# A change to a kernel

A Trainium2 kernel in raw Bass. Each change is traced through the code before it is run; then its result is given, and at the end why.

## The inputs

From the reference program:

~~~python
D_MODEL = 1024
BATCH = 1
SEQ = 512
DEPTH = 2
HEAD_DIM = 64
N_HEADS_A = 8
N_HEADS_B = 8
N_KV_HEADS_B = 2
DILATED_BRANCHES = ((128, 1), (512, 4), (2048, 16))
WINDOW_B = 128
REL_BUCKETS = 32
REL_MAX_DIST = 1024
N_REL_HEADS = N_HEADS_A + N_HEADS_B
D_ATTN_IN = (3 * N_HEADS_A + N_HEADS_B + 2 * N_KV_HEADS_B) * HEAD_DIM
D_ATTN_OUT = (N_HEADS_A + N_HEADS_B) * HEAD_DIM
RWKV_HEAD = 64
RWKV_HEADS = D_MODEL // RWKV_HEAD
DECAY_LORA = 64
AAA_LORA = 64
GATE_LORA = 128
D_FF = 4 * D_MODEL
N_ATTN_LAYERS = (DEPTH + 1) // 2
N_RWKV_LAYERS = DEPTH // 2
NORM_EPS = 1e-6
GN_EPS = 64e-5
NEG_INF = -1e30
F32 = jnp.float32
DEPTH_2 = 1
PLE_DIM = 256
S5_WIDTH = 512
S5_GROUP = 16
S5_GROUPS = S5_WIDTH // S5_GROUP
S5_STATE = 64
S5_DT_MIN = 1e-3
S5_DT_MAX = 1e-1
LRU_WIDTH = 1280
LRU_HEADS = 10
LRU_HEAD_DIM = LRU_WIDTH // LRU_HEADS
LRU_C = 8.0
CONV_WIDTH = 4
IN_COLS = 2 * S5_WIDTH + 2 * LRU_WIDTH + 2 * D_MODEL
_drawn_inputs = setup_inputs
def setup_inputs(seed=0):
    out = dict(first_inputs(seed))
    for name, value in second_inputs(seed + 1).items():
        if name != "x":
            out[name + "_2"] = value
    return out
def setup_inputs(seed=0):
    import zlib
    import numpy as np
    out = dict(_drawn_inputs(seed))
    spreads = {}
    factors = {'attn_sink': 8.0,
     'rk_gn_b': 4.613,
     'rk_w1': 5.709,
     'rk_w2': 6.013,
     's5_a_re_2': 64.0,
     's5_a_im_2': 37.576,
     's5_log_dt_2': 45.056,
     's5_b_re_2': 52.864,
     's5_b_im_2': 54.632,
     's5_c_re_2': 52.768,
     's5_c_im_2': 51.952,
     'conv_b_2': 5.697,
     'lru_b_a_2': 44.761,
     'lru_b_x_2': 8.0,
     'g_post_2': 2.849}
    for name, (base, spread) in spreads.items():
        noise = np.random.default_rng([zlib.crc32(name.encode()), seed]).standard_normal(out[name].shape)
        drawn = base * np.exp(spread * noise) if base else spread * noise
        out[name] = __import__('jax').numpy.asarray(drawn.astype(out[name].dtype))
    for name, factor in factors.items():
        out[name] = (out[name] * factor).astype(out[name].dtype)
    return out
~~~

## The kernel

This version passes the check below. Parts that the changes do not touch are left out, as marked.

~~~python
from contextlib import ExitStack
import numpy as np
import concourse.bass as bass
from concourse import mybir
P = 128
SEQ = 512
D = 1024
DT = D // P
FF = 4 * D
FT = FF // P
HEAD = 64
NORM_EPS = 1e-6
# ... lines 13 to 15 left out
UPB = 8
RING = 4
AHEAD = 2
BLOCK = UPB * P
CH = 64
NCH = SEQ // CH
LEVELS = 6
S5W, S5G, S5N = 512, 32, 64
ST = S5G * S5N // P
XT = S5W // P
LRUW = 1280
LT = LRUW // P
CONV = 4
# ... lines 29 to 52 left out
def plan():
    first_block, first_tile, last_tile, split_count = {}, {}, [], []
    tile = split = 0
    for name, n, k in DENSE:
        first_block[name], first_tile[name] = len(last_tile), tile
        units = n * k
        for b in range(-(-units // UPB)):
            last = min(units, (b + 1) * UPB) - 1
# ... lines 61 to 66 left out
SHAPE = {name: (n, k) for name, n, k in DENSE}
# ... lines 68 to 79 left out
for _name, _n in [("norm_g", 8 * DT), ("mu_prev", 6 * DT), ("mu_next", 6 * DT), ("k_k", DT), ("k_a", DT),
# ... lines 81 to 83 left out
                  ("sink", 16)]:
    COLS[_name] = _at
    _at += _n
# ... lines 87 to 95 stand in the diff
def constants():
    c = np.zeros((P, NCONST), np.float32)
    def put(name, a):
        c[:, CONSTS[name]:CONSTS[name] + a.shape[1]] = a
    heads = np.kron(np.eye(P // HEAD), np.ones((HEAD, HEAD)))
    put("mean", np.full((P, P), 1.0 / D))
# ... lines 102 to 107 stand in the diff
    def both(m):
        return np.concatenate([m, m], axis=0)
    def level(rows_first, l):
        w = 1 << l
        same = (row // (2 * w)) == (col // (2 * w))
        low, high = (row, col) if rows_first else (col, row)
        return same & (low // w % 2 == 0) & (high // w % 2 == 1)
    put("eye", both(np.eye(CH)))
# ... lines 116 to 122 stand in the diff
    d = np.arange(2 * SEQ) - (SEQ - 1)
    n = np.abs(d)
    nf = np.maximum(n, 1).astype(np.float32)
# ... lines 126 to 135 left out
def program(nc, t, out):
    ctx = ExitStack()
    with ctx:
# ... lines 139 to 141 left out
        def sem(name):
            if name not in sems:
                sems[name] = ctx.enter_context(nc.semaphore(name))
            return sems[name]
        def rounded(name, buf, width, first=0, dtype=F32R):
# ... lines 147 to 176 left out
        def bank(b, width=SEQ):
            return ps[:, b * SEQ:b * SEQ + width]
# ... lines 179 to 186 left out
        def const(name, i=0, width=P):
            return consts[:, CONSTS[name] + i * width:CONSTS[name] + (i + 1) * width]
        def square_tile(n, x):
            return u_tile(x) if n % 2 else sq[:, x % 2 * SEQ:(x % 2 + 1) * SEQ]
        def of_head(a, e):
            return a[e * HEAD:(e + 1) * HEAD, :]
        def chunks(a):
            return a.rearrange("p (c s) -> p c s", c=NCH)
        def mask(name, i):
            return const(name, i, CH).unsqueeze(1).to_broadcast([P, NCH, CH])
# ... lines 197 to 199 left out
        def derived(at, n=1):
# ... lines 201 to 247 left out
        FEATURES, SCORES = ["al", "ro", "ka", "be", "kd", "g"], ["L", "Ma", "Mb", "Mr", "T", "TT", "LM"]
        feats = [[{name: spare.pop(0) for name in FEATURES} for _ in range(2)] for _ in range(2)]
        R = [{name: spare.pop(0) for name in SCORES} for _ in range(2)]
# ... lines 251 to 256 left out
        v_alone = [sq[:, e * SEQ:(e + 1) * SEQ] for e in range(2)]
        v_st = R[1]["TT"]
        w_alone, u_alone, *s_alone = [[[alone_b[d][e][:, k * CH:(k + 1) * CH] for e in range(2)] for d in range(2)]
                                      for k in range(4)]
        p_end = [[take(NCH) for _ in range(2)] for _ in range(2)]
# ... lines 262 to 270 left out
        def unit(u_, m, c):
            n, d = u_
            return n(2 * m, d * m + c)
        def by_scores(u_, c):
            n, d = u_
            return n(15, 8 * d + c)
# ... lines 277 to 393 left out
        def _(pe):
# ... lines 395 to 437 left out
                    nc.tensor.matmul(bank(7), const("mean"), square_tile(n, x),
                                     start=x == 0, stop=x == DT - 1).then_inc(sem("sq_used"), 1)
# ... lines 440 to 528 left out
                nc.tensor.matmul(bank(6 + x % 2), const("head_sum"), sq[:, x % 2 * SEQ:(x % 2 + 1) * SEQ],
                                 start=True, stop=True).then_inc(sem("kk_summed"), 1)
# ... lines 531 to 540 left out
            def each(out, a, alone):
                pe.nop(nofuse=True)
                for c in range(NCH):
                    for e in range(2):
# ... lines 545 to 556 stand in the diff
                for at in range(0, SEQ, P):
                    mm = nc.tensor.transpose(out[:, at:at + P], a[:, at:at + P], const("ident"))
                return mm
            def level_product(out, a, pad, l, h):
                pe.nop(nofuse=True)
                of = pad.rearrange("p (e m b h w) -> p e m b h w", e=2, m=NCH, h=2, w=1 << l)
                for m in range(NCH):
                    rows, block = slice(m % 2 * CH, (m % 2 + 1) * CH), slice(m // 2 * P, (m // 2 + 1) * P)
                    to = out[rows, block].rearrange("p (e b h w) -> p e b h w", e=2, h=2, w=1 << l)
                    mm = nc.tensor.matmul(to[:, :, :, h, :], a[:, m * CH:(m + 1) * CH], of[:, :, m, :, h, :],
                                          start=True, stop=True)
                return mm
            A, B, C, O = [[bank(4 * d + x) for d in range(2)] for x in range(4)]
            def hidden_out(f, step):
                n, d = f
                pe.wait_ge(sem("lora2_landed"), n(16, 16))
# ... lines 573 to 589 stand in the diff
            def slot(k, F, s, S, o, Q, f, o_freed):
                d = k[1] if k else 1 - s[1]
                r, q = R[d], 1 - d
                def chunk(j):
                    c = j if q == 0 else NCH - 1 - j
                    return slice(c * CH, (c + 1) * CH)
                def scan_w(j):
# ... lines 597 to 599 left out
                    if j == 0:
                        pe.wait_ge(sem("masked_v"), unit(s, 3, 3))
                        pe.wait_ge(sem("turned"), unit(s, 2, 2))
                        pe.wait_ge(sem("v_turned"), s[0](1, 1))
                    else:
                        pe.wait_ge(sem("state_ready"), unit(s, 7, j))
                    pe.nop(nofuse=True)
                    for e in range(2):
                        rows = slice(e * HEAD, (e + 1) * HEAD)
                        if j == 0:
                            mm = nc.tensor.matmul(A[q][rows, 0:CH], R[q]["Ma"][:, at], v_alone[e][:, at],
                                                  start=True, stop=True)
                        else:
# ... lines 613 to 626 stand in the diff
                    at = chunk(j)
                    if j == 0:
                        pe.wait_ge(sem("t_updated"), unit(s, 5, 5))
                    pe.wait_ge(sem("w_taken"), unit(s, 8, j + 1))
                    pe.nop(nofuse=True)
                    for e in range(2):
# ... lines 633 to 664 stand in the diff
                        for e in range(2):
                            nc.tensor.matmul(A[q][e * HEAD:(e + 1) * HEAD, 0:CH], R[q]["Ma"][:, nxt], v_alone[e][:, nxt],
                                             start=True, stop=False)
                def level_x(l):
                    if not k:
                        return
# ... lines 671 to 677 stand in the diff
                    level_product(A[d], r["LM"], r["T_pad"], l, new_columns(d)).then_inc(sem("x_ready"), 1)
                def level_t(l):
                    if not k:
# ... lines 681 to 686 stand in the diff
                        return
                    pe.wait_ge(sem("t_updated"), unit(k, 5, l))
                    turned_blocks(C[d], r["T"]).then_inc(sem("tt_ready"), 1)
                scan_w(0)
                if k:
# ... lines 692 to 731 stand in the diff
                    scan_u(l + 2)
                    level_t(l)
# ... lines 734 to 758 stand in the diff
                slot((n, 1), G[1], (n, 0), G[0], (prev, 1) if prev else None, H[1], (nxt, 0) if nxt else None, None)
            first, last = (lambda per, c=0: c), (lambda per, c=0: (DT - 1) * per + c)
            hidden_out((first, 0), 0)
            for step in (1, 2):
                pe.wait_ge(sem("z_taken"), step)
                hidden_out((first, 0), step)
            pe.wait_ge(sem("z_taken"), 3)
            over_pairs(pe, pair)
# ... lines 767 to 775 stand in the diff
            mlp(1, 6)
            mean_square(8)
            def s5_in(p):
# ... lines 779 to 783 left out
                for x in range(2):
                    for j in (2 * p, 2 * p + 1):
                        m, rows = j // 4, slice(j % 4 * 32, j % 4 * 32 + 32)
                        mm = nc.tensor.matmul(bank(2 + 2 * (j % 2) + x), s5b[rows, (2 * m + x) * P:(2 * m + x + 1) * P],
                                              tile(s5x, m)[rows, :], start=True, stop=True)
                mm.then_inc(sem("s5_in"), 1)
            def s5_out(p):
# ... lines 791 to 794 left out
                for n in range(4):
                    for j in (2 * p, 2 * p + 1):
                        rows = slice(j % 4 * 32, j % 4 * 32 + 32)
# ... lines 798 to 800 left out
                        mm = nc.tensor.matmul(bank(6 + m % 2)[rows, :], w, v, start=n == 0, stop=n == 3)
# ... lines 802 to 834 left out
        def _(act):
# ... lines 836 to 851 left out
                nc.scalar.activation(rstd[:, :], bank(7), ACT.Sqrt, bias=const("eps", 0, 1)).then_inc(sem("rms_ready"), 1)
# ... lines 853 to 1011 left out
            for x in range(DT):
# ... lines 1013 to 1015 left out
                nc.scalar.activation(sq[:, x % 2 * SEQ:(x % 2 + 1) * SEQ], tile(kTr, x), ACT.Square,
                                     scale=col("k_k", x)).then_inc(sem("kk_squared"), 1)
# ... lines 1018 to 1022 left out
            def alone(dst, src, name):
                for e in range(2):
                    ins = nc.scalar.activation(of_head(dst[e], e), of_head(src, e), ACT.Copy)
                ins.then_inc(sem(name), 1)
            act.wait_ge(sem("alone_zeroed"), 10)
            def decay_in(f, F):
                n, d = f
                act.wait_ge(sem("z_ready"), unit(f, 3, 1))
                nc.scalar.activation(F["al"], bank(4 * (1 - d) + 3), ACT.Sigmoid, bias=pair_col("w0", n, d)
                                     ).then_inc(sem("z_taken"), 1)
            def rate_in(f, F):
                n, d = f
                act.wait_ge(sem("z_ready"), unit(f, 3, 2))
                nc.scalar.activation(F["be"], bank(4 * (1 - d) + 3), ACT.Sigmoid, bias=pair_col("a0", n, d)
                                     ).then_inc(sem("z_taken"), 1)
            def gate_in(f, F):
                act.wait_ge(sem("z_ready"), unit(f, 3, 3))
                nc.scalar.activation(F["g"], bank(4 * (1 - f[1]) + 3), ACT.Copy).then_inc(sem("z_taken"), 1)
            def decays(f, F):
                act.wait_ge(sem("decay_summed"), unit(f, 1, 1))
                nc.scalar.activation(F["ka"], F["ro"], ACT.Exp, scale=DECAY).then_inc(sem("decays_ready"), 1)
                nc.scalar.activation(F["al"], F["al"], ACT.Exp, scale=-DECAY).then_inc(sem("decays_ready"), 1)
                act.wait_ge(sem("decays_ready"), unit(f, 3, 1))
                nc.scalar.activation(F["ro"], F["ro"], ACT.Exp, scale=-DECAY).then_inc(sem("decays_ready"), 1)
            def spread_al(f, F):
                act.wait_ge(sem("al_ready"), unit(f, 1, 1))
                alone(R[f[1]]["al_alone"], F["al"], "spread")
# ... lines 1050 to 1063 stand in the diff
                    if not s:
# ... lines 1065 to 1070 stand in the diff
                        ins = nc.scalar.activation(cut(of_head(r["X_pad"][:, p * SEQ:(p + 1) * SEQ], p), l, new_columns(d)),
                                                   cut(of_head(bank(4 * d), p), l, new_columns(d)), ACT.Copy)
                    ins.then_inc(sem("x_taken"), 1)
                def level_turn(l):
                    act.wait_ge(sem("tt_ready"), unit(k, 5, l + 1))
                    nc.scalar.activation(cut(r["TT"], l, 1 - new_columns(d)), cut(bank(4 * d + 2), l, 1 - new_columns(d)),
                                         ACT.Copy).then_inc(sem("tt_taken"), 1)
                scan_w(0)
# ... lines 1079 to 1143 stand in the diff
            mlp(1, 6)
            for b in range(AHEAD):
                split_high(FIRST_BLOCK["w_in"] + b)
# ... lines 1147 to 1149 left out
            for n, (name, x) in enumerate(IN_TILES):
# ... lines 1151 to 1154 left out
                if name == "s5x":
                    nc.scalar.activation(tile(s5x, x), src, ACT.Copy).then_inc(y_taken, 1)
                elif name == "lrux":
                    nc.scalar.activation(lrux[:, x * LPAD + CONV - 1:(x + 1) * LPAD], src, ACT.Copy).then_inc(y_taken, 1)
# ... lines 1159 to 1218 left out
        def _(dve):
            V_ = nc.vector
# ... lines 1221 to 1252 left out
            TT, TS, STT = V_.tensor_tensor, V_.tensor_scalar, V_.scalar_tensor_tensor
# ... lines 1254 to 1419 left out
            def decay_sums(f, F):
                d = f[1]
                dve.wait_ge(sem("z_taken"), unit(f, 3, 1))
                src, dst = (F["al"], F["ro"]) if d == 0 else (F["al"][:, ::-1], F["ro"][:, ::-1])
                V_.tensor_tensor_scan(dst, const("carry", 0, SEQ), src, 0.0, ALU.mult, ALU.add
                                      ).then_inc(sem("decay_scanned"), 1)
                dve.wait_ge(sem("decay_scanned"), unit(f, 1, 1))
                TT(F["al"], F["ro"], F["al"], ALU.subtract).then_inc(sem("decay_summed"), 1)
            def key_factor(f, F):
                n = f[0]
                dve.wait_ge(sem("z_taken"), unit(f, 3, 2))
                TS(F["kd"], F["be"], pair_col("k_a", n), der[:, bass.ds(n(1, OMKA), 1)], ALU.mult, ALU.add
                   ).then_inc(sem("kd_factor"), 1)
            def decayed(f, F, ends_at):
                n, d = f
                dve.wait_ge(sem("decays_ready"), unit(f, 3, 3))
                V_.tensor_copy(ends_at[d], ends(F["ro"], d)).then_inc(sem("p_end_ready"), 1)
                STT(out=F["al"], in0=F["al"], scalar=-1.0, in1=pair_tile(kk, n), op0=ALU.mult, op1=ALU.mult
# ... lines 1438 to 1446 stand in the diff
            def out_inverse(o, F, part):
                dve.wait_ge(sem("deviation"), unit(o, 1, 1))
                at = slice(part * SEQ // 2, (part + 1) * SEQ // 2)
                V_.reciprocal(F["ka"][:, at], F["ka"][:, at]).then_inc(sem("deviation_inverse"), 1)
            def out_scaled(o, F):
                n, d = o
                dve.wait_ge(sem("deviation_inverse"), unit(o, 2, 2))
                TT(F["al"], F["al"], F["ka"], ALU.mult).then_inc(sem("o_scaled"), 1)
                dve.wait_ge(sem("o_scaled"), unit(o, 1, 1))
                dve.wait_ge(sem("bonus_done"), unit(o, 1, 1))
                STT(out=F["al"], in0=F["al"], scalar=pair_col("gn_w", n), in1=F["ro"], op0=ALU.mult, op1=ALU.add
                    ).then_inc(sem("with_bonus"), 1)
                dve.wait_ge(sem("with_bonus"), unit(o, 1, 1))
                STT(out=F["al"] if d else pair_tile(rT, n), in0=F["al"], scalar=pair_col("gn_b", n), in1=F["g"],
                    op0=ALU.add, op1=ALU.mult).then_inc(sem("dir_gated"), 1)
# ... lines 1462 to 1468 stand in the diff
                    if not s:
                        return
                    dve.wait_ge(sem("u_ready"), unit(s, 8, j + 1))
# ... lines 1472 to 1486 stand in the diff
                def level_t(l):
                    dve.wait_ge(sem("dt_ready"), unit(k, 5, l))
                    to = cut(r["T"], l, new_columns(d))
                    TT(to, to, cut(bank(4 * d + 1), l, new_columns(d)), ALU.add).then_inc(sem("t_updated"), 1)
                def level_pad(l):
                    for e in range(2):
                        to = cut(of_head(r["T_alone"][e], e), l, new_columns(d))
                        ins = TT(to, to, cut(of_head(bank(4 * d + 1), e), l, new_columns(d)), ALU.add)
# ... lines 1495 to 1552 stand in the diff
            out_scaled((last, 1), G[1])
            post_norm(5, ("norm_g", 5 * DT), kTr)
# ... lines 1555 to 1558 left out
            def convolve(x):
# ... lines 1560 to 1564 left out
                for n in range(1, CONV):
                    ins = STT(out=part if n < CONV - 1 else conv[x], in0=tap(n), scalar=col("conv_w", n * LT + x),
# ... lines 1567 to 1569 left out
                    else:
                        ins.then_inc(sem("conv_ready"), 1)
# ... lines 1572 to 1646 left out
        def _(pool):
# ... lines 1648 to 1698 left out
            def rates(f, F):
                n = f[0]
                pool.wait_ge(sem("kd_factor"), unit(f, 1, 1))
                pool.nop(nofuse=True)
                G.tensor_tensor(F["kd"], F["kd"], pair_tile(kTr, n), ALU.mult).then_inc(sem("kd_ready"), 1)
                G.tensor_tensor(F["be"], F["be"], pair_tile(kk, n), ALU.mult).then_inc(sem("rate_kk"), 1)
            def scaled_keys(f, F):
                pool.wait_ge(sem("decays_ready"), unit(f, 3, 3))
                pool.wait_ge(sem("rate_kk"), unit(f, 1, 1))
                G.tensor_tensor(F["be"], F["be"], F["ka"], ALU.mult).then_inc(sem("be_ready"), 1)
                pool.wait_ge(sem("be_ready"), unit(f, 1, 1))
                pool.wait_ge(sem("kd_ready"), unit(f, 1, 1))
                G.tensor_tensor(F["ka"], F["ka"], F["kd"], ALU.mult).then_inc(sem("features_p"), 1)
            eye = const("eye", 0, CH).unsqueeze(1).to_broadcast([P, NCH, CH])
            def slot(k, before, f, E):
# ... lines 1714 to 1720 stand in the diff
                pool.wait_ge(sem("l_copied"), unit(k, 1, 1))
                level_mask(1)
                if d == 0:
                    if before:
# ... lines 1725 to 1737 stand in the diff
                slot((n, 1), None, (nxt, 0) if nxt else None, there[0])
            first = lambda per, c=0: c
            for a in alone_a + alone_b + [v_alone]:
                for e in range(2):
                    G.memset(a[e], 0.0).then_inc(sem("alone_zeroed"), 1)
            rates((first, 0), feats[0][0])
# ... lines 1744 to 1777 left out
    both = lambda w: np.concatenate([w[0, 0], w[0, 1]], axis=1)
# ... lines 1779 to 1790 left out
        for part, at in (("a", slice(0, half)), ("b", slice(half, FF))):
# ... lines 1792 to 1820 left out
        j, n, rows = g // 2, S5N * (g % 2), g * 16 % P
# ... lines 1822 to 1838 left out
~~~

## The check

Each version is built for the chip and then run in the instruction-level simulator with its race detector on. The run must end, and the outputs must be finite and agree with the reference within bounds. A version can fail by a data race, a semaphore race, a deadlock, NaN or inf, wrong values, a read of memory that it has not written, or a refusal by the build. The simulator fills memory that was never written with NaN and refuses most reads of bytes that still belong to an earlier tile.

## Change 1, to the kernel above

~~~diff
--- before.py
+++ after.py
@@ -87,9 +87,9 @@
 NCOLS = _at
 CONSTS = {}
 _at = 0
-for _name, _n in [("mean", P), ("head_sum", P), ("head_mean", P), ("ident", P), ("iota", SEQ), ("carry", SEQ),
+for _name, _n in [("mean", P), ("head_sum", P), ("head_mean", P), ("ident", P), ("center", P), ("iota", SEQ), ("carry", SEQ),
                   ("eye", CH), ("incl", 2 * CH), ("strict", 2 * CH), ("level_n", 2 * CH),
-                  ("level", 2 * LEVELS * CH), ("eps", 4)]:
+                  ("level", 2 * (LEVELS - 1) * CH), ("eps", 4)]:
     CONSTS[_name] = _at
     _at += _n
 NCONST = _at
@@ -102,6 +102,7 @@
     put("head_sum", heads)
     put("head_mean", heads / HEAD)
     put("ident", np.eye(P))
+    put("center", np.eye(P) - heads / HEAD)
     put("iota", np.broadcast_to(np.arange(SEQ, dtype=np.float32), (P, SEQ)))
     put("carry", np.broadcast_to(np.arange(SEQ) % CH != 0, (P, SEQ)))
     row, col = np.arange(CH)[:, None], np.arange(CH)[None, :]
@@ -116,7 +117,7 @@
     put("incl", np.concatenate([both(row <= col), both(row >= col)], axis=1))
     put("strict", np.concatenate([both(row < col), both(row > col)], axis=1))
     put("level_n", np.concatenate([both(level(True, 0)), both(level(False, 0))], axis=1))
-    put("level", np.concatenate([both(level(d == 1, l)) for d in range(2) for l in range(LEVELS)], axis=1))
+    put("level", np.concatenate([both(level(d == 1, l)) for d in range(2) for l in range(1, LEVELS)], axis=1))
     put("eps", np.broadcast_to(np.array([NORM_EPS, GN_EPS, 0.0, 1.0], np.float32), (P, 4)))
     return c
 def bias_constants():
@@ -545,12 +546,12 @@
                         rows, at = slice(e * HEAD, (e + 1) * HEAD), slice(c * CH, (c + 1) * CH)
                         mm = nc.tensor.matmul(out[rows, at], a[:, at], alone[e][:, at], start=True, stop=True)
                 return mm
-            def each_turned(out, a):
+            def each_turned(out, a, by="ident"):
                 pe.nop(nofuse=True)
                 for c in range(NCH):
                     for e in range(2):
                         rows, at = slice(e * HEAD, (e + 1) * HEAD), slice(c * CH, (c + 1) * CH)
-                        mm = nc.tensor.matmul(out[rows, at], a[:, at], const("ident")[:, e * CH:(e + 1) * CH],
+                        mm = nc.tensor.matmul(out[rows, at], a[:, at], const(by)[:, e * CH:(e + 1) * CH],
                                               start=True, stop=True)
                 return mm
             def turned_blocks(out, a):
@@ -573,17 +574,12 @@
                 k = 2 * step + d
                 nc.tensor.matmul(O[1 - d], lora2[:, k * P:(k + 1) * P], [lo_w, lo_w, lo_a, lo_a, lo_g[0], lo_g[1]][k],
                                  start=True, stop=True).then_inc(sem("z_ready"), 1)
-            def out_mean(o, F):
-                pe.wait_ge(sem("o_copied"), unit(o, 1, 1))
-                nc.tensor.matmul(O[o[1]], const("head_mean"), F["al"], start=True, stop=True
-                                 ).then_inc(sem("mean_ready"), 1)
             def out_bonus(o, F):
-                pe.wait_ge(sem("o_centered"), unit(o, 1, 1))
+                pe.wait_ge(sem("deviation"), unit(o, 1, 1))
                 pe.wait_ge(sem("bonus_terms"), unit(o, 1, 1))
                 nc.tensor.matmul(O[o[1]], const("head_sum"), F["kd"], start=True, stop=True
                                  ).then_inc(sem("bonus_ready"), 1)
             def out_variance(o, F):
-                pe.wait_ge(sem("bonus_done"), unit(o, 1, 1))
                 pe.wait_ge(sem("o_squared"), unit(o, 1, 1))
                 nc.tensor.matmul(O[o[1]], const("head_mean"), F["be"], start=True, stop=True
                                  ).then_inc(sem("var_ready"), 1)
@@ -613,14 +609,6 @@
                             mm = nc.tensor.matmul(A[q][rows, 0:CH], S["al"][:, at], s_alone[j % 2][q][e],
                                                   start=False, stop=True)
                     mm.then_inc(sem("w_ready"), 1)
-                    if j == NCH - 1:
-                        return
-                    for e in range(2):
-                        rows = slice(e * HEAD, (e + 1) * HEAD)
-                        nc.tensor.matmul(C[q][rows, 0:CH], S["ka"][:, at], v_alone[e][:, at], start=True, stop=False)
-                        if j:
-                            nc.tensor.matmul(C[q][rows, 0:CH], const("eye", 0, CH), s_alone[j % 2][q][e],
-                                             start=False, stop=False)
                 def scan_u(j):
                     if not s:
                         return
@@ -633,32 +621,41 @@
                         rows = slice(e * HEAD, (e + 1) * HEAD)
                         mm = nc.tensor.matmul(B[q][rows, 0:CH], R[q]["T"][:, at], w_alone[q][e], start=True, stop=True)
                     mm.then_inc(sem("u_ready"), 1)
-                    if j == 0:
-                        if k:
-                            pe.wait_ge(sem("z_taken"), unit(k, 3, 3))
-                        else:
-                            pe.wait_ge(sem("deviation"), unit(o_freed, 1, 1))
-                        pe.nop(nofuse=True)
+                    if j == NCH - 1:
+                        return
                     for e in range(2):
-                        nc.tensor.matmul(O[q][e * HEAD:(e + 1) * HEAD, at], v_alone[e][:, at], R[q]["Mr"][:, at],
-                                         start=True, stop=False)
+                        rows = slice(e * HEAD, (e + 1) * HEAD)
+                        nc.tensor.matmul(C[q][rows, 0:CH], S["ka"][:, at], v_alone[e][:, at], start=True, stop=False)
                         if j:
-                            nc.tensor.matmul(O[q][e * HEAD:(e + 1) * HEAD, at], s_alone[j % 2][q][e], S["ro"][:, at],
+                            nc.tensor.matmul(C[q][rows, 0:CH], const("eye", 0, CH), s_alone[j % 2][q][e],
                                              start=False, stop=False)
                 def scan_s(j):
                     if not s:
                         return
                     at = chunk(j)
                     pe.wait_ge(sem("u_taken"), unit(s, 8, j + 1))
-                    pe.nop(nofuse=True)
                     if j < NCH - 1:
+                        pe.nop(nofuse=True)
                         for e in range(2):
                             mm = nc.tensor.matmul(C[q][e * HEAD:(e + 1) * HEAD, 0:CH], S["be"][:, at], u_alone[q][e],
                                                   start=False, stop=True)
                         mm.then_inc(sem("s_ready_rw"), 1)
+                def scan_o(j):
+                    if not s:
+                        return
+                    at = chunk(j)
+                    if j == 0:
+                        if k:
+                            pe.wait_ge(sem("z_taken"), unit(k, 3, 3))
+                        else:
+                            pe.wait_ge(sem("bonus_done"), unit(o_freed, 1, 1))
+                    pe.nop(nofuse=True)
                     for e in range(2):
-                        mm = nc.tensor.matmul(O[q][e * HEAD:(e + 1) * HEAD, at], u_alone[q][e], R[q]["Mb"][:, at],
-                                              start=False, stop=True)
+                        rows = slice(e * HEAD, (e + 1) * HEAD)
+                        nc.tensor.matmul(O[q][rows, at], v_alone[e][:, at], R[q]["Mr"][:, at], start=True, stop=False)
+                        if j:
+                            nc.tensor.matmul(O[q][rows, at], s_alone[j % 2][q][e], S["ro"][:, at], start=False, stop=False)
+                        mm = nc.tensor.matmul(O[q][rows, at], u_alone[q][e], R[q]["Mb"][:, at], start=False, stop=True)
                     mm.then_inc(sem("o_ready_rw"), 1)
                     if j < NCH - 1:
                         nxt = chunk(j + 1)
@@ -671,7 +668,7 @@
                     pe.wait_ge(sem("level_masked"), unit(k, 5, l))
                     if l == 1:
                         pe.wait_ge(sem("t_alone"), unit(k, 1, 1))
-                        pe.wait_ge(sem("masked_v"), unit(k, 3, 3))
+                        pe.wait_ge(sem("masked_v"), unit(k, 3, 2))
                     else:
                         pe.wait_ge(sem("t_alone_updated"), unit(k, 4, l - 1))
                         pe.wait_ge(sem("x_taken"), unit(k, 5, l - 1))
@@ -681,6 +678,8 @@
                         return
                     pe.wait_ge(sem("x_taken"), unit(k, 5, l))
                     pe.wait_ge(sem("tt_taken"), unit(k, 5, l))
+                    if l == 1:
+                        pe.wait_ge(sem("turned"), unit(k, 2, 1))
                     level_product(B[d], r["TT"], r["X_pad"], l, new_columns(d)).then_inc(sem("dt_ready"), 1)
                 def level_turn(l):
                     if not k:
@@ -692,40 +691,39 @@
                     pe.wait_ge(sem("features_p"), unit(k, 1, 1))
                     pe.wait_ge(sem("spread"), unit(k, 2, 1))
                     each(A[d], F["be"], r["al_alone"]).then_inc(sem("scores_ready"), 1)
-                    pe.wait_ge(sem("spread"), unit(k, 2, 2))
-                    if o:
-                        pe.wait_ge(sem("o_copied"), unit(o, 1, 1))
-                    each(O[d], F["ka"], r["ro_alone"]).then_inc(sem("scores_ready"), 1)
                 scan_u(0)
                 if k:
                     each(C[d], F["ka"], r["al_alone"]).then_inc(sem("scores_ready"), 1)
                 scan_s(0)
+                scan_o(0)
                 scan_w(1)
                 if k:
                     pe.wait_ge(sem("n_copied"), unit(k, 1, 1))
                     each_turned(B[d], r["N"]).then_inc(sem("scores_ready"), 1)
+                scan_u(1)
+                if k:
+                    pe.wait_ge(sem("spread"), unit(k, 2, 2))
                     each(A[d], F["be"], r["ro_alone"]).then_inc(sem("scores_ready"), 1)
-                scan_u(1)
-                if f:
-                    pe.wait_ge(sem("masked_v"), unit(k, 3, 1))
-                    hidden_out(f, 0)
                 scan_s(1)
+                if k:
+                    if o:
+                        pe.wait_ge(sem("o_squared"), unit(o, 1, 1))
+                    each(O[d], F["ka"], r["ro_alone"]).then_inc(sem("scores_ready"), 1)
+                scan_o(1)
                 scan_w(2)
                 if k:
-                    pe.wait_ge(sem("masked_v"), unit(k, 3, 2))
+                    pe.wait_ge(sem("masked_v"), unit(k, 3, 1))
                     pe.wait_ge(sem("t_started"), unit(k, 1, 1))
                     turned_blocks(C[d], r["T"]).then_inc(sem("tt_ready"), 1)
+                scan_u(2)
+                if k:
+                    pe.wait_ge(sem("l_copied"), unit(k, 1, 1))
+                    each_turned(B[d], F["be"]).then_inc(sem("scores_ready"), 1)
+                scan_s(2)
                 if f:
-                    pe.wait_ge(sem("z_taken"), unit(f, 3, 1))
-                    hidden_out(f, 1)
-                scan_u(2)
-                if o:
-                    if f:
-                        pe.wait_ge(sem("z_taken"), unit(f, 3, 2))
-                    elif k:
-                        pe.wait_ge(sem("masked_v"), unit(k, 3, 1))
-                    out_mean(o, Q)
-                scan_s(2)
+                    pe.wait_ge(sem("masked_v"), unit(k, 3, 3))
+                    hidden_out(f, 0)
+                scan_o(2)
                 for l in range(1, LEVELS):
                     scan_w(l + 2)
                     level_x(l)
@@ -734,25 +732,31 @@
                     scan_s(l + 2)
                     if l < LEVELS - 1:
                         level_turn(l)
-                    if o and l == 1:
+                    if f and l == 1:
+                        pe.wait_ge(sem("z_taken"), unit(f, 3, 1))
+                        hidden_out(f, 1)
+                    if o and l == 2:
+                        if f:
+                            pe.wait_ge(sem("z_taken"), unit(f, 3, 2))
+                        elif k:
+                            pe.wait_ge(sem("masked_v"), unit(k, 3, 3))
+                        out_variance(o, Q)
+                    if o and l == 3:
                         out_bonus(o, Q)
-                    if o and l == 2:
-                        out_variance(o, Q)
-                    if f and l == 3:
+                    if f and l == 4:
                         if o:
-                            pe.wait_ge(sem("deviation"), unit(o, 1, 1))
+                            pe.wait_ge(sem("bonus_done"), unit(o, 1, 1))
                         else:
                             pe.wait_ge(sem("z_taken"), unit(f, 3, 2))
                         hidden_out(f, 2)
+                    scan_o(l + 2)
                 if k:
                     pe.wait_ge(sem("tt_taken"), unit(k, 5, 5))
                     each_turned(C[d], F["ka"]).then_inc(sem("scores_ready"), 1)
-                    pe.wait_ge(sem("x_taken"), unit(k, 5, 5))
-                    each_turned(A[d], F["be"]).then_inc(sem("scores_ready"), 1)
                     if d == 0:
-                        pe.wait_ge(sem("t_updated"), unit(k, 5, 5))
+                        pe.wait_ge(sem("z_taken"), unit(f, 3, 3))
                         pe.wait_ge(sem("v_staged"), k[0](1, 1))
-                        each_turned(B[d], v_st).then_inc(sem("scores_ready"), 1)
+                        each_turned(O[d], v_st, "center").then_inc(sem("scores_ready"), 1)
             def pair(parity, n, prev, nxt):
                 G, H = feats[parity], feats[1 - parity]
                 slot((n, 0), G[0], (prev, 1) if prev else None, H[1], (prev, 0) if prev else None, H[0], (n, 1), None)
@@ -767,9 +771,8 @@
             before = lambda per, c=0: (DT - 2) * per + c
             G = feats[(DT - 1) % 2]
             slot(None, None, (last, 1), G[1], (last, 0), G[0], None, (before, 1))
-            out_mean((last, 1), G[1])
+            out_variance((last, 1), G[1])
             out_bonus((last, 1), G[1])
-            out_variance((last, 1), G[1])
             pe.wait_ge(sem("pair_done"), DT)
             dense("o", lambda x: tile(rT, x))
             mean_square(5)
@@ -1050,14 +1053,16 @@
             def spread_ro(f, F):
                 act.wait_ge(sem("features_v"), unit(f, 1, 1))
                 alone(R[f[1]]["ro_alone"], F["ro"], "spread")
-            def out_square(o, F):
-                act.wait_ge(sem("o_centered"), unit(o, 1, 1))
-                nc.scalar.activation(F["be"], F["al"], ACT.Square).then_inc(sem("o_squared"), 1)
+            def out_copy(s, F):
+                act.wait_ge(sem("o_ready_rw"), unit(s, 8, 8))
+                nc.scalar.activation(F["al"], bank(4 * s[1] + 3), ACT.Copy).then_inc(sem("o_copied"), 1)
+            def out_square(s, F):
+                nc.scalar.activation(F["be"], bank(4 * s[1] + 3), ACT.Square).then_inc(sem("o_squared"), 1)
             def out_deviation(o, F):
                 act.wait_ge(sem("var_ready"), unit(o, 1, 1))
                 nc.scalar.activation(F["ka"], bank(4 * o[1] + 3), ACT.Sqrt, bias=const("eps", 1, 1)
                                      ).then_inc(sem("deviation"), 1)
-            def slot(k, F, s, S, o, Q, f, E):
+            def slot(k, F, s, S, o, Q, f, E, s_ends):
                 d = k[1] if k else 1 - s[1]
                 r, q = R[d], 1 - d
                 def scan_w(j):
@@ -1065,6 +1070,15 @@
                         return
                     act.wait_ge(sem("w_ready"), unit(s, 8, j + 1))
                     alone(w_alone[q], bank(4 * q, CH), "w_taken")
+                def scan_s(j):
+                    if not s or j == NCH - 1:
+                        return
+                    c = j if q == 0 else NCH - 1 - j
+                    act.wait_ge(sem("s_ready_rw"), unit(s, 7, j + 1))
+                    for e in range(2):
+                        ins = nc.scalar.activation(of_head(s_alone[(j + 1) % 2][q][e], e), of_head(bank(4 * q + 2, CH), e),
+                                                   ACT.Copy, scale=of_head(s_ends[q][:, c:c + 1], e))
+                    ins.then_inc(sem("state_ready"), 1)
                 def level_x(l):
                     act.wait_ge(sem("x_ready"), unit(k, 5, l))
                     for p in range(2):
@@ -1079,65 +1093,67 @@
                 if k:
                     act.wait_ge(sem("scores_ready"), by_scores(k, 1))
                     nc.scalar.activation(r["N"], bank(4 * d), ACT.Copy).then_inc(sem("n_copied"), 1)
+                scan_s(0)
+                if o:
+                    out_square(o, Q)
+                if k:
+                    spread_ro(k, F)
                 scan_w(1)
                 if k:
-                    act.wait_ge(sem("scores_ready"), by_scores(k, 4))
+                    act.wait_ge(sem("scores_ready"), by_scores(k, 3))
                     nc.scalar.activation(r["L"], bank(4 * d + 1), ACT.Copy).then_inc(sem("l_copied"), 1)
-                if f:
-                    decay_in(f, E)
+                scan_s(1)
+                scan_w(2)
                 if k:
                     act.wait_ge(sem("scores_ready"), by_scores(k, 5))
                     act.wait_ge(sem("t_started"), unit(k, 1, 1))
                     alone(r["T_alone"], r["T"], "t_alone")
-                scan_w(2)
+                scan_s(2)
                 if k:
                     act.wait_ge(sem("tt_ready"), unit(k, 5, 1))
                     nc.scalar.activation(r["TT"], bank(4 * d + 2), ACT.Copy).then_inc(sem("tt_taken"), 1)
-                if f:
-                    rate_in(f, E)
+                    act.wait_ge(sem("scores_ready"), by_scores(k, 6))
+                    nc.scalar.activation(F["be"], bank(4 * d + 1), ACT.Copy).then_inc(sem("turned"), 1)
                 for l in range(1, LEVELS):
                     scan_w(l + 2)
                     if k:
                         level_x(l)
-                        if l < LEVELS - 1:
-                            level_turn(l)
+                    scan_s(l + 2)
+                    if k and l < LEVELS - 1:
+                        level_turn(l)
                     if f and l == 1:
+                        decay_in(f, E)
+                        rate_in(f, E)
+                    if f and l == 2:
                         decays(f, E)
-                    if o and l == 2:
-                        out_square(o, Q)
                     if o and l == 3:
                         out_deviation(o, Q)
-                    if f and l == 3:
+                    if f and l == 4:
                         spread_al(f, E)
-                    if f and l == 4:
-                        gate_in(f, E)
+                if f:
+                    gate_in(f, E)
                 if k:
-                    act.wait_ge(sem("scores_ready"), by_scores(k, 6))
+                    act.wait_ge(sem("scores_ready"), by_scores(k, 7))
                     nc.scalar.activation(F["ka"], bank(4 * d + 2), ACT.Copy).then_inc(sem("turned"), 1)
-                    act.wait_ge(sem("scores_ready"), by_scores(k, 7))
-                    nc.scalar.activation(F["be"], bank(4 * d), ACT.Copy).then_inc(sem("turned"), 1)
                 if s:
-                    act.wait_ge(sem("o_ready_rw"), unit(s, 8, 8))
-                    nc.scalar.activation(S["al"], bank(4 * q + 3), ACT.Copy).then_inc(sem("o_copied"), 1)
+                    out_copy(s, S)
                 if k and d == 0:
                     act.wait_ge(sem("scores_ready"), by_scores(k, 8))
-                    alone(v_alone, bank(4 * d + 1), "v_turned")
-                if f:
-                    spread_ro(f, E)
+                    alone(v_alone, bank(4 * d + 3), "v_turned")
             def pair(parity, n, prev, nxt):
                 G, H = feats[parity], feats[1 - parity]
-                slot((n, 0), G[0], (prev, 1) if prev else None, H[1], (prev, 0) if prev else None, H[0], (n, 1), G[1])
-                slot((n, 1), G[1], (n, 0), G[0], (prev, 1) if prev else None, H[1], (nxt, 0) if nxt else None, H[0])
+                here, there = p_end[parity], p_end[1 - parity]
+                slot((n, 0), G[0], (prev, 1) if prev else None, H[1], (prev, 0) if prev else None, H[0], (n, 1), G[1], there)
+                slot((n, 1), G[1], (n, 0), G[0], (prev, 1) if prev else None, H[1], (nxt, 0) if nxt else None, H[0], here)
             first, last = (lambda per, c=0: c), (lambda per, c=0: (DT - 1) * per + c)
             decay_in((first, 0), feats[0][0])
             rate_in((first, 0), feats[0][0])
             gate_in((first, 0), feats[0][0])
             decays((first, 0), feats[0][0])
             spread_al((first, 0), feats[0][0])
-            spread_ro((first, 0), feats[0][0])
             over_pairs(act, pair)
             G = feats[(DT - 1) % 2]
-            slot(None, None, (last, 1), G[1], (last, 0), G[0], None, None)
+            slot(None, None, (last, 1), G[1], (last, 0), G[0], None, None, p_end[(DT - 1) % 2])
             out_square((last, 1), G[1])
             out_deviation((last, 1), G[1])
             take_out("o", 5, kTr)
@@ -1438,9 +1454,6 @@
                     ).then_inc(sem("al_ready"), 1)
                 dve.wait_ge(sem("p_end_ready"), unit(f, 1, 1))
                 TT(F["ro"], F["ro"], pair_tile(rT, n), ALU.mult).then_inc(sem("features_v"), 1)
-            def out_center(o, F):
-                dve.wait_ge(sem("mean_ready"), unit(o, 1, 1))
-                TT(F["al"], F["al"], bank(4 * o[1] + 3), ALU.subtract).then_inc(sem("o_centered"), 1)
             def out_bonus(o, F):
                 dve.wait_ge(sem("bonus_ready"), unit(o, 1, 1))
                 TT(F["ro"], pair_tile(vTr, o[0]), bank(4 * o[1] + 3), ALU.mult).then_inc(sem("bonus_done"), 1)
@@ -1462,7 +1475,7 @@
                 if d:
                     dve.wait_ge(sem("dir_gated"), unit(o, 1, 1))
                     TT(pair_tile(rT, n), pair_tile(rT, n), F["al"], ALU.add).then_inc(sem("pair_done"), 1)
-            def slot(k, F, s, S, o, Q, f, E, s_ends, f_ends):
+            def slot(k, F, s, S, o, Q, f, E, f_ends):
                 d = k[1] if k else 1 - s[1]
                 r, q = R[d], 1 - d
                 def scan_u(j):
@@ -1472,15 +1485,6 @@
                     for e in range(2):
                         ins = V_.tensor_copy(of_head(u_alone[q][e], e), of_head(bank(4 * q + 1, CH), e))
                     ins.then_inc(sem("u_taken"), 1)
-                def scan_s(j):
-                    if not s or j == NCH - 1:
-                        return
-                    c = j if q == 0 else NCH - 1 - j
-                    dve.wait_ge(sem("s_ready_rw"), unit(s, 7, j + 1))
-                    for e in range(2):
-                        ins = TS(of_head(s_alone[(j + 1) % 2][q][e], e), of_head(bank(4 * q + 2, CH), e),
-                                 of_head(s_ends[q][:, c:c + 1], e), None, ALU.mult)
-                    ins.then_inc(sem("state_ready"), 1)
                 def masked(ready, name, b, kind):
                     dve.wait_ge(sem("scores_ready"), by_scores(k, ready))
                     TT(chunks(r[name]), chunks(bank(4 * d + b)), mask(kind, d), ALU.mult).then_inc(sem("masked_v"), 1)
@@ -1495,58 +1499,48 @@
                     ins.then_inc(sem("t_alone_updated"), 1)
                 scan_u(0)
                 if k:
-                    masked(2, "Mr", 3, "incl")
-                scan_s(0)
-                if k:
                     dve.wait_ge(sem("n_copied"), unit(k, 1, 1))
                     TT(chunks(r["T"]), chunks(r["N"]), mask("level_n", d), ALU.mult).then_inc(sem("n_masked"), 1)
-                    masked(3, "Ma", 2, "strict")
+                    masked(2, "Ma", 2, "strict")
                 scan_u(1)
                 if k:
                     dve.wait_ge(sem("features_p"), unit(k, 1, 1))
                     STT(out=F["kd"], in0=F["kd"], scalar=pair_col("r_k", k[0]), in1=pair_tile(rT, k[0]), op0=ALU.mult,
                         op1=ALU.mult).then_inc(sem("bonus_terms"), 1)
-                scan_s(1)
+                    masked(4, "Mb", 0, "incl")
+                scan_u(2)
                 if k:
-                    masked(5, "Mb", 0, "incl")
-                if f:
-                    decay_sums(f, E)
-                scan_u(2)
-                scan_s(2)
-                if f:
-                    key_factor(f, E)
-                if o:
-                    out_center(o, Q)
+                    masked(5, "Mr", 3, "incl")
                 for l in range(1, LEVELS):
                     scan_u(l + 2)
                     if k:
                         level_t(l)
-                    scan_s(l + 2)
                     if k and l < LEVELS - 1:
                         level_pad(l)
-                    if o and l == 2:
+                    if f and l == 1:
+                        decay_sums(f, E)
+                    if f and l == 2:
+                        key_factor(f, E)
+                    if f and l == 3:
+                        decayed(f, E, f_ends)
+                    if o and l == 4:
                         out_bonus(o, Q)
-                    if f and l == 2:
-                        decayed(f, E, f_ends)
-                    if o and l in (3, 4):
-                        out_inverse(o, Q, l - 3)
+                        out_inverse(o, Q, 0)
                 if o:
+                    out_inverse(o, Q, 1)
                     out_scaled(o, Q)
             def pair(parity, n, prev, nxt):
                 G, H = feats[parity], feats[1 - parity]
                 here, there = p_end[parity], p_end[1 - parity]
-                slot((n, 0), G[0], (prev, 1) if prev else None, H[1], (prev, 0) if prev else None, H[0], (n, 1), G[1],
-                     there, here)
-                slot((n, 1), G[1], (n, 0), G[0], (prev, 1) if prev else None, H[1], (nxt, 0) if nxt else None, H[0],
-                     here, there)
+                slot((n, 0), G[0], (prev, 1) if prev else None, H[1], (prev, 0) if prev else None, H[0], (n, 1), G[1], here)
+                slot((n, 1), G[1], (n, 0), G[0], (prev, 1) if prev else None, H[1], (nxt, 0) if nxt else None, H[0], there)
             first, last = (lambda per, c=0: c), (lambda per, c=0: (DT - 1) * per + c)
             decay_sums((first, 0), feats[0][0])
             key_factor((first, 0), feats[0][0])
             decayed((first, 0), feats[0][0], p_end[0])
             over_pairs(dve, pair)
             G = feats[(DT - 1) % 2]
-            slot(None, None, (last, 1), G[1], (last, 0), G[0], None, None, p_end[(DT - 1) % 2], None)
-            out_center((last, 1), G[1])
+            slot(None, None, (last, 1), G[1], (last, 0), G[0], None, None, None)
             out_bonus((last, 1), G[1])
             for part in range(2):
                 out_inverse((last, 1), G[1], part)
@@ -1714,7 +1708,7 @@
                 d = k[1]
                 r = R[d]
                 def level_mask(l):
-                    G.tensor_tensor(chunks(r["LM"]), chunks(r["L"]), mask("level", d * LEVELS + l), ALU.mult
+                    G.tensor_tensor(chunks(r["LM"]), chunks(r["L"]), mask("level", d * (LEVELS - 1) + l - 1), ALU.mult
                                     ).then_inc(sem("level_masked"), 1)
                 pool.wait_ge(sem("n_masked"), unit(k, 1, 1))
                 G.tensor_tensor(chunks(r["T"]), chunks(r["T"]), eye, ALU.add).then_inc(sem("t_started"), 1)
@@ -1725,13 +1719,13 @@
                         pool.wait_ge(sem("dt_ready"), unit(before, 5, 5))
                         pool.nop(nofuse=True)
                     G.tensor_copy(v_st, pair_tile(vTr, k[0])).then_inc(sem("v_staged"), 1)
-                if f:
-                    rates(f, E)
                 for l in range(2, LEVELS):
                     pool.wait_ge(sem("x_ready"), unit(k, 5, l - 1))
                     level_mask(l)
-                    if f and l == 4:
-                        scaled_keys(f, E)
+                    if f and l == 3:
+                        rates(f, E)
+                if f:
+                    scaled_keys(f, E)
             def pair(parity, n, prev, nxt):
                 here, there = feats[parity], feats[1 - parity]
                 slot((n, 0), (prev, 1) if prev else None, (n, 1), here[1])
~~~

### Trace

1. The diff, hunk by hunk.
 - Constants: "center" (P columns) is added and "level" shrinks from 2·6·64 to 2·5·64.
 - PE helpers: `each_turned` gains `by`, `out_mean` goes, `out_bonus` waits on `deviation`, and `out_variance` drops `bonus_done`.
 - PE scan: the C[q] opening moves to `scan_u`. The O[q] products gather in a new `scan_o`.
 - PE levels: `level_x(1)` waits `masked_v` 2, and `level_t(1)` also waits `turned` 1.
 - PE slot: scores are reordered, `be` is turned early in B[d], and v is turned in O[0] by "center". Hidden and output steps move.
 - ACT: `out_copy` and `out_square` read bank 4d+3. `scan_s` moves here with `s_ends`, `spread_ro` moves into slot k, and f and o work moves.
 - DVE: `out_center` and `scan_s` go, and masks and f/o work are reordered.
 - Pool: the mask index changes, and `rates` and `scaled_keys` come later.

2. Constants. Added 128 columns and removed 2·64 = 128, so NCONST is unchanged. The mask index `d * (LEVELS - 1) + l - 1` gives 0..4 for d=0 and 5..9 for d=1. The list is built over `range(1, LEVELS)` per d, so they agree. Level 0 comes from "level_n".

3. Does centering v equal centering the output? `each_turned` gives [time, value] = v_stᵀ · (I − heads/64), centred over a head's value axis. The terms w = Ma v + al s, u = T w, the state and o are all linear in v, and mix only key or time axes. State scaling is by `of_head(s_ends[q][:, c:c+1], e)` per key row. Centering therefore commutes with the scan, and O holds the centred o. The bonus uses `pair_tile(vTr, o[0])`, uncentred, and is added afterwards as before. The values 63/64 and −1/64 are exact.

4. Score counts. PE order is: 1 N in A, 2 Ma in C, 3 L in B, 4 Mb in A, 5 Mr in O, 6 `be` in B, 7 `ka` in C, 8 v in O (d=0 only). That is 8+7 = 15, as `n(15, 8*d + c)` needs. ACT waits 1, 3, 5, 6, 7, 8. DVE waits 2, 4, 5 for C, A, O. All match. `masked_v` is 1 = Ma, 2 = Mb, 3 = Mr. `turned_blocks(C)` waits 1, `level_x(1)` into A waits 2, and `hidden_out(f, 0)` into O waits 3.

5. Bank O[d] through one slot.
 - The old output is read by `out_copy` (previous slot) and `out_square`. PE waits `o_squared` before Mr.
 - Mr is read by DVE, then hidden 0 waits `masked_v` 3. Hidden 1 waits `z_taken` 1, and variance waits `z_taken` 2.
 - Bonus waits `deviation`, hidden 2 waits `bonus_done`, and v waits `z_taken` 3.
 - Next slot: `scan_w(0)` waits `v_turned`, and `scan_o(0)` waits `z_taken` of k, which is the former f.
 - With (last,1) as k there is no f. Variance waits `masked_v` 3, and the tail's `scan_o(0)` waits `bonus_done` of (before,1).
 - In the first pair's slot (0,1) there is no o. `scan_o(0)` waits for z 6, which covers the initial gate read of bank 7 before Mr.
 
 Every reader precedes the next writer. What last used bank 3 before slot (0,0) is in left-out lines.

6. Banks A, B, C. A[d]: N is copied (`n_copied`) before Mb. X of level 5 is read before `scan_w(0)` of the next slot because `level_t(5)` waits `x_taken` 5. B[d]: the turned `be` waits `l_copied`, and dt 1 waits `turned` 1. `scan_u(0)` waits `t_updated` 5. C[q]: `scan_u(j)` opens it after `scan_w(j)` waited `state_ready` j. At j=0 `turned` 2 covers it. The group closes in `scan_s(j)`, and between them PE writes only banks of d. A[q]'s prefetched group, opened in `scan_o(j)`, closes in `scan_w(j+1)` with no A[q] write between.

7. Early overwrite of F["be"]. ACT copies after score 6. PE's reads of the old `be` are scores 1, 4 and 6, all earlier in PE order, and PSUM writes land in issue order. F["ka"] waits for score 7.

8. State on ACT. `scan_s(j)` writes s_alone[(j+1)%2], last read in iteration j−1. For j=3, buffer 0 was read by `scan_w(2)`, `scan_u(2)` and `scan_o(2)`, all before PE's `scan_s(3)` increments `s_ready_rw` to 4. At j=0 no state is read, and j=7 returns. u_alone is rewritten after `u_ready` j+2, which follows `scan_o(j)`. The scale is a [64,1] pointer, which the Trainium skill's ScalarE page allows per partition.

9. p_end. Is it ready for ACT? `spread_ro(s)` in the previous slot waited `features_v`, incremented after `p_end_ready`. Is it overwritten? Slot (n,0) reads `there`[1] while DVE writes `here`[1]; slot (n,1) reads `here`[0] and DVE writes `there`[0]. The rewrite follows `decays_ready` from ACT a slot later.

10. `spread_ro` now runs in slot k. Counts remain al, ro per unit, so `spread` 1 and 2 hold. The definition of `ro_alone` is left out; ten zeroings suggest sharing with direction d's w/u/s buffers. Even then, `out_copy` waited `o_ready_rw` 8 before this write, and X_pad is written after `x_ready` 1, which follows score 5.

11. Removed waits. `o_copied` has no waiter now. `out_scaled` reads F["al"] after `deviation_inverse`, from `deviation`, which ACT issues after a wait on `var_ready`. That needed `o_squared`, later than `out_copy` on the strict FIFO of ACT. Passing `alone` likewise increments only on its last instruction. `out_square` has no wait, but `out_copy` before it waited `o_ready_rw` 8, so S["be"] is free.

12. First half of a slot, for cycles. PE `scan_w(1)` needs `state_ready` 1: ACT needs score 1 and `s_ready_rw` 1, both issued. `scan_u(1)` needs `w_taken` 2, after `features_v` from the prior slot. Score 5 needs `o_squared`, early on ACT. `tt_ready` 1 needs `masked_v` 1 and `t_started`, independent of score 5. `scan_s(2)` needs `u_taken` 3, before DVE's masked(5). No cycle.

13. Level loop.
 - l=1: hidden 1 waits `z_taken` 1, given after `level_turn(1)`, which PE issued first. DVE `decay_sums` uses the same value.
 - l=2: `decays` waits `decay_summed` from DVE at l=1, and `key_factor` has `z_taken` 2.
 - Pool masks level 3, then `rates` waits `kd_factor`; mask 4 follows.
 - l=3: `out_bonus` waits `deviation`, whose variance came at l=2.
 - l=4: hidden 2 waits `bonus_done`. DVE needs dt 4, already issued. `spread_al` waits `al_ready` from l=3.
 - End: `gate_in` precedes the score 7 wait, and v waits `z_taken` 3. `scaled_keys` releases `features_p` for the next slot.
 
 No wait points forward.

14. E buffers are distinct from F, S, Q in both slots (for (n,0): G[1], G[0], H[1], H[0]). Their old role as o ended in the prior slot, before `masked_v` 3 that opens hidden 0. v_alone is rewritten after score 8, past `scan_o(7)`.

15. Weighing: every moved access met an ordering line. The riskiest is `scan_s` on ACT rewriting s_alone, closed by PE issuing `scan_o(j-1)` before `s_ready_rw` j+1. The remaining doubt sits in left-out lines, namely buffer aliases and bank 3 at entry. The forecast is a pass.

Verdict before the run: it passes the check (chance of passing: 85 in 100).

### Result

The version passed the check. It also gave the right result on a Trainium2 chip.

## Why change 1 passed

A near version deadlocked:

~~~text
DeadlockException: Deadlock detected!
simulate(): machine quiescent with 29 timeline(s) still parked — deadlock:
  core 0 I-11426: parked on SemWait { wait: SyncWait { sync_type: semaphore, id: 163, ant_name: Some("x_ready"), wait_mode: sem_ge_imm, wait_value: Some(2), wait_reg: None }, receive_overhead_ns: 8 }
  core 0 I-14794: parked on SemWait { wait: SyncWait { sync_type: semaphore, id: 167, ant_name: Some("dt_ready"), wait_mode: sem_ge_imm, wait_value: Some(2), wait_reg: None }, receive_overhead_ns: 7 }
[cut]
~~~

From that version to this one:

~~~diff
--- before.py
+++ after.py
@@ -1720,11 +1720,11 @@
                         pool.nop(nofuse=True)
                     G.tensor_copy(v_st, pair_tile(vTr, k[0])).then_inc(sem("v_staged"), 1)
-                if f:
-                    rates(f, E)
                 for l in range(2, LEVELS):
                     pool.wait_ge(sem("x_ready"), unit(k, 5, l - 1))
                     level_mask(l)
-                    if f and l == 4:
-                        scaled_keys(f, E)
+                    if f and l == 3:
+                        rates(f, E)
+                if f:
+                    scaled_keys(f, E)
             def pair(parity, n, prev, nxt):
                 here, there = feats[parity], feats[1 - parity]
~~~

The easiest place to break is Pool's order in `slot`. `rates(f, E)` waits on `kd_factor`, which DVE now raises only in `key_factor` at `l == 2`, after `level_t(2)` has waited for `dt_ready` 2. PE issues that product after `level_x(2)`, which waits for `level_masked` 2, and Pool supplies that with `level_mask(2)`.

The near version called `rates(f, E)` before the level loop. Pool then waited for `kd_factor` before it had masked level 2, DVE waited for `dt_ready`, and PE could not start level 2. This closes a cycle. The message's waits at `x_ready` 2 and `dt_ready` 2 fit the first slot. It prints no wait on `kd_factor` in the part shown, so that link comes from the code.

Here `if f and l == 3:` puts `rates` after masks 2 and 3. DVE reaches `key_factor` without needing mask 4, so the wait ends. `scaled_keys` follows the loop, and its `decays_ready` values come from ACT at `l == 2`, also before mask 4 is needed. The deciding rule is in the code: each queue meets its waits in program order.

The trace in hindsight. The forecast was right. Step 13 decided it: "Pool masks level 3, then `rates` waits `kd_factor`; mask 4 follows", with `key_factor` at l=2.

Step 9 is false in "The rewrite follows `decays_ready` from ACT a slot later": `p_end` entries read in slot (n,0) are rewritten in slot (n+1,0), and those read in (n,1) in (n+1,1), two slots later. The safety claim stands.

Step 13 did not spell out the `decays_ready` wait of `scaled_keys`; it closes through `decays` at `l == 2`.

Steps 5 and 10 left bank 3 at entry and the aliases of `ro_alone` to omitted lines. The passing check with its race detector shows no fault there.

To carry over. When work for the next unit moves later on one engine, retrace each other engine's wait on it: the waiting queue must first have issued everything the producer needs to reach that point, here the level masks ahead of `rates`.
